# A change to a kernel

A Trainium2 kernel in raw Bass. Each change is traced through the code before it is run; then its result is given, and at the end why.

## The inputs

From the reference program:

~~~python
D_MODEL = 1024
BATCH = 1
SEQ = 256
DEPTH = 1
HGRN_EXPAND = 128
HGRN_WIDTH = D_MODEL
HGRN_HEADS = HGRN_WIDTH // HGRN_EXPAND
HGRN_HEAD_V = HGRN_WIDTH // HGRN_HEADS
HGRN_CHUNK = 16
POOL_WINDOWS = (2, 4, 8, 16)
POOL_GROUPS = len(POOL_WINDOWS)
POOL_WIDTH = D_MODEL
POOL_GROUP_DIM = POOL_WIDTH // POOL_GROUPS
D_FF = 4 * D_MODEL
IN_COLS = 4 * HGRN_WIDTH + POOL_WIDTH + 2 * D_MODEL
DEEPNORM_ALPHA = (2.0 * DEPTH) ** 0.25
DEEPNORM_BETA = (8.0 * DEPTH) ** -0.25
LN_EPS = 1e-5
RMS_EPS = 1e-6
N_MEM = 256
EPS = 1e-6
NEG = -1e30
ROPE_THETA = 10000.0
MOBA_HEADS = 8
MOBA_HD = 64
MOBA_WIDTH = MOBA_HEADS * MOBA_HD
MOBA_BLOCK = 256
MOBA_TOPK = 3
Q_CHUNK = 128
GMLP_GROUPS = 8
GMLP_GD = 64
GMLP_WIDTH = GMLP_GROUPS * GMLP_GD
GMLP_CHUNK = 128
N_BRANCH = 2
IN_COLS_2 = 3 * MOBA_WIDTH + 2 * GMLP_WIDTH + N_BRANCH * D_MODEL
XA_HEADS = 4
XA_HD = 128
XA_WIDTH = XA_HEADS * XA_HD
PEER_HEADS = 8
PEER_NKEYS = 128
PEER_N = PEER_NKEYS * PEER_NKEYS
PEER_DQ = 256
def setup_inputs(seed=0):
    out = dict(first_inputs(seed))
    for name, value in second_inputs(seed + 1).items():
        if name != "x":
            out[name + "_2"] = value
    return out
def setup_inputs(seed=0):
    import zlib
    import numpy as np
    out = dict(_drawn_inputs(seed))
    spreads = {}
    factors = {'lb_logits': 3.216,
     'hgrn_norm_g': 3.805,
     'norm_mix_g_2': 4.353,
     'gmlp_norm_g_2': 6.915,
     'norm_xa_g_2': 8.0,
     'norm_mem_g_2': 8.0,
     'norm_ffn_g_2': 27.84,
     'final_g_2': 31.91}
    for name, (base, spread) in spreads.items():
        noise = np.random.default_rng([zlib.crc32(name.encode()), seed]).standard_normal(out[name].shape)
        drawn = base * np.exp(spread * noise) if base else spread * noise
        out[name] = __import__('jax').numpy.asarray(drawn.astype(out[name].dtype))
    for name, factor in factors.items():
        out[name] = (out[name] * factor).astype(out[name].dtype)
    return out
~~~

## The kernel

This version passes the check below. Parts that the changes do not touch are left out, as marked.

~~~python
from contextlib import ExitStack
import numpy as np
import concourse.bass as bass
import concourse.mybir as mybir
P = 128
T = 256
MT = T // P
D = 1024
DC = D // P
HEADS = 8
CH = 16
NCH = T // CH
# ... lines 13 to 17 left out
PH, NK, TOPK = 8, 128, 16
# ... lines 19 to 35 left out
BLOCK, RING, GROUPS = {}, {}, {}
# ... lines 37 to 41 left out
WIDE, WBLOCKS = {}, {}
_w = 0
for _n, _k in [("i", 2), ("wo", 2), ("down", 8), ("wo2", 2), ("xo", 1)]:
    WIDE[_n], WBLOCKS[_n] = _w, _k
# ... lines 46 to 82 left out
        self.eng, self.sem, self.n, self.dyn = eng, sem, 0, 0
        self.met = None
    def do(self, ins):
        ins.then_inc(self.sem, 1)
        self.n += 1
    def sync(self):
        self.wait(self.sem, self.dyn + self.n)
# ... lines 90 to 113 left out
def build(nc, weights, vecs, consts, xT, x, mem, rows, gws, gbs, subkeys, experts, out):
    ctx = ExitStack()
    with ctx:
# ... lines 117 to 131 left out
        def sem(name):
            return ctx.enter_context(nc.semaphore(name))
# ... lines 134 to 138 left out
        ident, ones = C("ident"), C("ones")
        raw = [unit(f"raw{s}", s, [P, DC, 256]) for s in range(4)]
        w_lo = [unit(f"w_lo{s}", s, [P, DC, 256], F32R) for s in range(4)]
        w_hi = [unit(f"w_hi{s}", 4 + s, [P, DC, 256], F32R) for s in range(4)]
# ... lines 143 to 145 left out
        opA, opB = pair("opA", 8, DC), pair("opB", 10, DC)
        both_C = unit("both_C", 12, [P, 2, DC, T], F32R)
        opC = both_C[:, 0, :, :], both_C[:, 1, :, :]
        XF = unit("XF", 14, [P, DC, T])
# ... lines 150 to 172 left out
        XR = unit("XR", 23, [P, MT, D])
# ... lines 174 to 199 left out
        MA = unit("MA", 9, [P, DC, T])
# ... lines 201 to 205 left out
        H4 = unit("H4", 10, [P, DC, T])
        PQW = {j: unit(f"PQW{j}", u, [P, DC, 256])
# ... lines 208 to 215 left out
        for n, u in enumerate((1, 2, 5, 6, 12)):
# ... lines 217 to 230 left out
        R = {u: unit(f"R{u}", u, [P, 2 * D]) for u in sorted(_uses)}
# ... lines 232 to 234 left out
        YO = unit("YO", 17, [P, MT, D])
# ... lines 236 to 252 left out
        coef = small("coef", [P, 2, TOPK])
# ... lines 254 to 265 left out
        psum = ctx.enter_context(nc.psum_tensor("ps", [P, 8, 512], F32))
        def bank(r):
            return psum[:, r % 2, :]
        def aux(a):
            return psum[:, 2 + a % 2, :]
# ... lines 271 to 277 left out
        def aux_bank(name, j):
            if name == "h4Ta":
                return psum[:, 4 + j, :]
            if name == "ln1T" and j >= 2:
                return psum[:, 4 + j, :]
            return psum[:, 2 + j, :] if name in TURNED and j >= 2 else aux(AUX[name] + j)
        def up_banks(s):
            return psum[:, 4 + 2 * (s % 2):6 + 2 * (s % 2), :]
# ... lines 286 to 288 left out
        def wait_query(eng, j, m):
            if m:
                eng.wait_ge(gemm_done, half_end(PQ0 + j))
            else:
                eng.wait_ge(half_done, 5 + j)
            return bank(RING["pq"] + QUERIES.index((j, m)))[:, 0:T]
        raw_ready = [sem(f"raw_ready{s}") for s in range(4)]
# ... lines 296 to 301 stand in the diff
        wide_drained = sem("wide_drained")
        aux_drained = [sem(f"aux_drained{s}") for s in range(2)]
        small_in, vec_in, x_in, xr_in, mem_in = sem("small_in"), sem("vec_in"), [sem("x_in0"), sem("x_in1")], sem("xr_in"), sem("mem_in")
        rows_in, gml_in, sk_in, rows2_in = (
            sem("rows_in"), sem("gml_in"), sem("sk_in"), sem("rows2_in"))
        dve_step, act_step, pool_step = sem("dve_step"), sem("act_step"), sem("pool_step")
        lb_diff, lb_exp = sem("lb_diff"), sem("lb_exp")
# ... lines 309 to 335 left out
        fin_x, fin_sq, fin_ms, fin_sd, fin_r, fin_y, fin_z, stored = (
            sem("fin_x"), sem("fin_sq"), sem("fin_ms"), sem("fin_sd"), sem("fin_r"), sem("fin_y"),
            sem("fin_z"), sem("stored"))
        def group(eng, stage, j):
            eng.wait_ge(gemm_done, group_end(stage, j))
            return bank(RING[stage] + j)
        def drain(ins, stage, j):
            ins.then_inc(drained[(RING[stage] + j) % 2], 1)
        def wait_drained(eng, stage, j):
            r = RING[stage] + j
            eng.wait_ge(drained[r % 2], r // 2 + 2)
        def wide(eng, stage, n):
            eng.wait_ge(gemm_done, half_end(BLOCK[stage] + WBLOCKS[stage] * (n // 2 + 1) - 1))
            return psum[:, 4 + n, :]
        def wait_wide(eng, stage, n):
            eng.wait_ge(wide_drained, WIDE[stage] + n)
# ... lines 352 to 354 left out
        def has_hi(eng, name, j):
            eng.wait_ge(split_hi, SPLIT[name] + j + 1)
        def has_lo(eng, name, j):
            eng.wait_ge(split_lo, SPLIT[name] + j + 1)
# ... lines 359 to 382 left out
        def wait_row(eng, it, k):
            if not isinstance(it, int):
                n = LOOPED[0] * TOPK + k
                eng.wait_ge(row_in[UNIT_OF[n]], (it - LOOPED[0]) * 16 + 16 * NTH[n])
                return R[UNIT_OF[n]]
            n = it * TOPK + k
            eng.wait_ge(row_in[UNIT_OF[n]], 16 * NTH[n])
            return R[UNIT_OF[n]]
# ... lines 391 to 394 left out
        def _(sp):
            def load_x(h):
                sp.dma_start(XF[:, 4 * h:4 * h + 4, :], xT[:, 4 * h:4 * h + 4, :]).then_inc(x_in[h], 16)
            def load(b, s, after=None):
                if after is not None:
                    sp.wait_ge(gemm_done, after)
                sp.dma_start(raw[s][:, :, :].rearrange("p a b -> p (a b)"),
# ... lines 402 to 418 stand in the diff
                    load(i * 4 + (4 + s), s, i * 8 + half_end(s))
            def load_query(j):
                sp.dma_start(PQW[j][:, :, :].rearrange("p a b -> p (a b)"), weights[PQ0 + j]
                             ).then_inc(pq_in[j], 16)
            load(BLOCK["xq"] + 1, (BLOCK["xq"] + 1) % 4, half_end(BLOCK["wo2"] + 1))
            sp.wait_ge(m2_ready, 4)
            load_query(2)
            load_query(3)
            for j in range(2):
                load(BLOCK["xo"] + j, (BLOCK["xo"] + j) % 4, half_end(BLOCK["wo2"] + 2 + j))
            load_query(6)
            load_query(7)
            for j in range(2):
# ... lines 432 to 442 stand in the diff
            def take(s, ready):
                pe.wait_ge(lo_ready, ready)
                return w_hi[s], w_lo[s]
            def free_bank(r):
                pe.wait_ge(drained[r % 2], r // 2 + 1)
            def parts(w, op):
                return ((w[0], op[1]), (w[1], op[0]), (w[0], op[0]))
            def across(dst, w, op, ks, first=True, last=True, k0=0):
                for c in range(2):
                    for i in ks:
                        for n, (a, b) in enumerate(parts(w, op)):
                            mm = pe.matmul(dst[:, c * T:(c + 1) * T], a[:, i, c * P:(c + 1) * P],
                                           b[:, k0 + i, :],
                                           start=(first and c == 0 and i == ks[0] and n == 0),
                                           stop=(last and i == ks[-1] and n == 2),
                                           skip_group_check=True)
                return mm
            def down(dst, w, op, ks, first=True, last=True, k0=0):
                for m in range(MT):
                    for i in ks:
                        for n, (a, b) in enumerate(parts(w, op)):
                            mm = pe.matmul(dst[:, m * 256:(m + 1) * 256],
                                           b[:, k0 + i, m * P:(m + 1) * P], a[:, i, :],
                                           start=(first and m == 0 and i == ks[0] and n == 0),
                                           stop=(last and i == ks[-1] and n == 2),
                                           skip_group_check=True)
                return mm
            def halves_of(kind, dst, s, op, ready, need=None, first=True, last=True, k0=0, mid=None):
                for h in range(2):
# ... lines 472 to 474 left out
                    if need:
                        has_lo(pe, *need[h])
                    kind(dst, w, op, range(4 * h, 4 * h + 4), first and h == 0, last and h == 1, k0
                         ).then_inc(gemm_done, 1)
            def one(stage, j, op, kind, need=None, mid=None):
                r, b = RING[stage] + j, BLOCK[stage] + j
                free_bank(r)
                halves_of(kind, bank(r), b % 4, op, half_end(b, 0), need, mid=mid)
            def query(j, m, hs=(0, 1)):
                i, b = QUERIES.index((j, m)), PQ0 + j
                r = RING["pq"] + i
                w = raw[b % 4] if j < 2 else PQW[j]
                for h in hs:
                    if h == 0:
                        free_bank(r)
                        pe.wait_ge(*((raw_ready[b % 4], 16 * (b // 4 + 1)) if j < 2 else (pq_in[j], 16)))
                    if j == 0:
                        wait_aux(pe, ("h4Ta", "h4Tb")[m], h)
                    for c in range(2):
                        for k in range(4 * h, 4 * h + 4):
                            mm = pe.matmul(bank(r)[:, c * P:(c + 1) * P], w[:, k, c * P:(c + 1) * P],
                                           H4[:, k, m * P:(m + 1) * P], start=(c == 0 and k == 0),
                                           stop=(k == 7), skip_group_check=True)
                    if m:
                        mm.then_inc(gemm_done, 1)
# ... lines 500 to 511 left out
            def wide_groups(stage, op, name=None, mid=None):
                for g in range(2):
                    if mid and g == 1:
                        mid()
                    for k in range(WBLOCKS[stage]):
                        b = BLOCK[stage] + WBLOCKS[stage] * g + k
                        for h in range(2):
                            w = take(b % 4, half_end(b, h))
                            if name and g == 0:
                                has_lo(pe, name, 2 * k + h)
                            for m in range(MT):
                                for i in (2 * h, 2 * h + 1):
                                    for n, (a, o) in enumerate(parts(w, op)):
                                        mm = pe.matmul(
                                            psum[:, 4 + 2 * g + m, :], o[:, 4 * k + i, m * P:(m + 1) * P],
# ... lines 527 to 529 left out
                                            skip_group_check=True)
# ... lines 531 to 533 left out
                            mm.then_inc(gemm_done, 1)
            def first_of(name):
                return ((name, 1), (name, 3))
            def halves(stage, j, op, kind, need=None):
                b = BLOCK[stage] + j
                for h in range(2):
                    r = RING[stage] + 2 * j + h
                    w = take(b % 4, half_end(b, h))
                    if need and h == 0:
                        has_lo(pe, need, 1)
                    free_bank(r)
                    kind(bank(r), w, op, range(4 * h, 4 * h + 4), k0=-4 * h).then_inc(gemm_done, 1)
            def free_aux(name, j=0):
                a = AUX[name] + j
                if name == "h4Ta":
                    wait_wide(pe, "xo", 1 + j)
# ... lines 550 to 552 left out
            def transposes(name, j, pieces):
                dst = free_aux(name, j)
                for n, src in enumerate(pieces):
                    mm = pe.transpose(dst[:, n * P:(n + 1) * P], src, ident)
                mm.then_inc(aux_done, 1)
            def to_across(name, src, j):
                transposes(name, j, [src[:, m, c * P:(c + 1) * P] for c in (2 * j, 2 * j + 1)
                                     for m in range(MT)])
            pe.wait_ge(zeros_in, 1)
# ... lines 562 to 568 stand in the diff
                one("q", j, opA, across)
            wide_groups("i", opA)
            def ke_turn(n):
                m, q = n // 2, n % 2
                if n == 0:
                    pe.wait_ge(small_in, 16)
                    pe.wait_ge(ke2_ready, 1)
                transposes("kT", n, [KE2[:, 4 * q + h, m * P:(m + 1) * P] for h in range(4)])
            def scores(n):
                m, q = n // 2, n % 2
                dst = free_aux("sc", n)
                for h in range(4):
                    t = slice(m * P, (m + 1) * P)
# ... lines 582 to 584 left out
            def cross(n):
                m, q = n // 2, n % 2
                dst = free_aux("sx", n)
                for h in range(4):
                    t = slice(m * P, (m + 1) * P)
# ... lines 590 to 592 left out
            def intra(q):
# ... lines 594 to 596 left out
                for h in range(4 * q, 4 * q + 4):
                    dst = psum[:, 4 + h // 2, (h % 2) * T:(h % 2 + 1) * T]
                    for m in range(MT):
                        mm = pe.matmul(dst[:, m * P:(m + 1) * P], VN[:, m, h, :], PT[:, m, h, :],
                                       start=(h % 2 == 0 and m == 0), stop=True,
                                       skip_group_check=True)
                mm.then_inc(intra_done, 1)
            def before(c):
# ... lines 605 to 608 left out
                for h in range(HEADS):
                    t0 = (h % 2) * T + c * PAIR
                    mm = pe.matmul(psum[:, 4 + h // 2, t0:t0 + PAIR], S[:, c % 2, h, :],
                                   Q[:, h, c * PAIR:(c + 1) * PAIR], start=False, stop=True,
                                   skip_group_check=True)
                if c == NPAIR - 1:
                    mm.then_inc(o_done, 1)
            def adds(c):
                rows_ = slice(PAIR * (c % 4), PAIR * (c % 4) + PAIR)
                for half in range(2):
                    dst = free_aux("U", 2 * c + half)
                    for h in range(4):
                        mm = pe.matmul(dst[:, h * P:(h + 1) * P], KN[rows_, c // 4, 4 * half + h, :],
                                       VN[rows_, c // 4, 4 * half + h, :], start=True, stop=True)
                    mm.then_inc(aux_done, 1)
            one("pv", 0, opA, across)
            ke_turn(0)
            ke_turn(1)
            one("pv", 1, opA, across)
            ke_turn(2)
            ke_turn(3)
            one("pv", 2, opA, across)
            scores(0)
            scores(1)
            one("pv", 3, opA, across)
            scores(2)
            scores(3)
            one("og", 0, opA, across)
            cross(0)
            cross(1)
            one("og", 1, opA, across)
            cross(2)
            cross(3)
            one("og", 2, opA, across)
# ... lines 643 to 645 left out
            for n in range(1, NPAIR):
                st, j = [("og", 3), ("ga", 0), ("ga", 1), ("ga", 2), ("ga", 3), ("gb", 0),
                         ("gb", 1)][n - 1]
                one(st, j, opA, across, mid=lambda: before(n))
                if n < NPAIR - 1:
                    adds(n)
            one("gb", 2, opA, across)
# ... lines 653 to 660 left out
            one("gb", 3, opA, across, mid=lambda: head_sums(1).then_inc(aux_done, 1))
            def pool_groups(h):
                b = BLOCK["pool"]
                w = take(b % 4, half_end(b, h))
                for g in (2 * h, 2 * h + 1):
                    has_lo(pe, "pooled", g)
                    r = RING["pool"] + g
                    free_bank(r)
                    mm = across(bank(r), w, opB, range(2 * g, 2 * g + 2))
                mm.then_inc(gemm_done, 1)
# ... lines 671 to 701 left out
            def up_block(s, ready, need=None):
                dst = up_banks(s)
                for h in range(2):
# ... lines 705 to 713 left out
                    mm.then_inc(gemm_done, 1)
# ... lines 715 to 757 left out
            def att_values(a):
# ... lines 759 to 762 left out
                for h in range(4):
# ... lines 764 to 766 left out
                    pe.matmul(o, V2[:, 0, vs], ATT[:, h, 0:T], start=True, stop=False,
                              skip_group_check=True)
# ... lines 769 to 808 left out
            def side_half(stage, op, g, m, k, h):
# ... lines 810 to 812 left out
                for i in (2 * h, 2 * h + 1):
                    for n, (a, o) in enumerate(parts(w, op)):
                        mm = pe.matmul(psum[:, 4 + 2 * m + g, :], o[:, 4 * k + i, m * P:(m + 1) * P],
# ... lines 816 to 818 left out
                                       skip_group_check=True)
                if m:
                    mm.then_inc(gemm_done, 1)
# ... lines 822 to 827 left out
            def both_sides(stage, op, name):
                nk = WBLOCKS[stage]
                for k in range(nk):
                    b = BLOCK[stage] + k
                    for h in range(2):
                        w = take(b % 4, half_end(b, h))
                        has_lo(pe, name, 2 * k + h)
                        for m in range(MT):
                            for i in (2 * h, 2 * h + 1):
                                for n, (a, o) in enumerate(parts(w, op)):
                                    mm = pe.matmul(psum[:, 4 + 2 * m, :], o[:, 4 * k + i, m * P:(m + 1) * P],
# ... lines 839 to 841 left out
                                                   skip_group_check=True)
                        mm.then_inc(gemm_done, 1)
# ... lines 844 to 850 left out
            def cross_query(m, pieces):
                r = RING["xq"] + m
                for k, h in pieces:
# ... lines 854 to 864 left out
                    if m:
                        mm.then_inc(gemm_done, 1)
# ... lines 867 to 871 left out
            def cross_scores(m, n):
# ... lines 873 to 875 left out
                for h in (2 * n, 2 * n + 1):
                    mm = pe.matmul(psum[:, 4 + 2 * m + n, (h % 2) * T:(h % 2 + 1) * T],
                                   QX[:, h, m * P:(m + 1) * P], KX[:, h, :], start=True, stop=True)
                mm.then_inc(quad_done, 1)
            def cross_turn(m, n):
                pe.wait_ge(att_p, 3 + 2 * m + n)
                for h in range(2):
                    for s in range(2):
                        mm = pe.transpose(psum[:, 4 + 2 * m + n, (2 * h + s) * P:(2 * h + s + 1) * P],
                                          XS[:, m, 2 * n + h, s * P:(s + 1) * P], ident)
# ... lines 886 to 919 left out
            has_lo(pe, *values_parts(0))
            side("xo", AXo, 0, 0)
            query_turn(1)
            side("xo", AXo, 1, 0)
# ... lines 924 to 935 left out
            has_lo(pe, *values_parts(1))
            side("xo", AXo, 0, 1)
            side("xo", AXo, 1, 1)
# ... lines 939 to 941 left out
            def sums(it, g):
                m = it // 8
                pe.wait_ge(dg_ready, 8 * it + g + 1)
                for k in range(*PICKS[it][g]):
                    rows_ = wait_row(pe, it, k)
                    for n in range(2):
                        mm = pe.matmul(psum[:, 4 + 2 * m + n, :], DIAG[:, k, :],
                                       rows_[:, D + n * 512:D + (n + 1) * 512],
                                       start=(it % 8 == 0 and k == 0), stop=True,
                                       skip_group_check=True)
# ... lines 952 to 973 left out
                    if g == 3:
                        head_scores(*one_)
                    if two_ and g in (3, 4):
                        query(*two_, (g - 3,))
                    if two_ and g == 6:
                        head_scores(*two_)
# ... lines 980 to 1003 stand in the diff
            def evac(stage, j, dst, func, further=True):
                pb = group(act, stage, j)
                drain(act.activation(dst, v3(pb, 2), func), stage, j)
                if further:
                    ahead(BLOCK[stage] + j + 3)
            def hi_of(j, src, op):
                act.activation(two(op, j)[0], src, ACT.Copy).then_inc(split_hi, 1)
            def hi_turned(name, j, op, gain=None):
                pa = batch(act, name, j)
                if gain is None:
                    return act.activation(two(op, j)[0], v3(pa, 2), ACT.Copy).then_inc(split_hi, 1)
                for c in (2 * j, 2 * j + 1):
                    g = vec[:, VEC[gain] + c:VEC[gain] + c + 1]
                    src = pa[:, (c % 2) * T:(c % 2 + 1) * T]
                    ins = act.activation(op[0][:, c, :], src, ACT.Copy, scale=g)
# ... lines 1019 to 1025 stand in the diff
            for j in range(4):
                evac("f", j, FK[:, 2 * j:2 * j + 2, :], ACT.Sigmoid)
            act.wait_ge(f_ready, 1)
            act.activation(KE[:, :, :], FK[:, :, :], ACT.Ln).then_inc(logf_ready, 1)
            for j in range(2):
                evac("q", j, Q[:, 2 * j:2 * j + 2, :], ACT.Silu)
            act.wait_ge(g_ready, 1)
# ... lines 1033 to 1038 left out
            ahead(14)
            for j in range(4):
                evac("pv", j, PV[:, 2 * j:2 * j + 2, :], ACT.Copy)
                for n in (2 * j, 2 * j + 1) if j < 2 else ():
                    pa = batch(act, "kT", n)
                    drain_aux(act.activation(KN[:, n // 2, 4 * (n % 2):4 * (n % 2) + 4, :], v3(pa, 4),
                                             ACT.Copy), "kT", n)
            def after_chunks():
                act.wait_ge(o_done, 1)
                act.activation(SQ[:, :, :, :].rearrange("p h m t -> p (h m t)"),
                               psum[:, 4:8, :].rearrange("p a b -> p (a b)"), ACT.Square
# ... lines 1050 to 1054 left out
            for st_, dst in (("og", OG), ("ga", GA), ("gb", GB)):
# ... lines 1056 to 1058 left out
                for j in range(4):
# ... lines 1060 to 1062 left out
                    if (st_, j) == ("gb", 2):
                        act.wait_ge(o_var, 1)
                        act.activation(st16[:, :], st16[:, :], ACT.Sqrt).then_inc(o_std, 1)
                        has_lo(act, "pooled", 3)
                        act.dma_start(XR[:, :, :], x.rearrange("(m p) d -> p m d", p=P)
# ... lines 1068 to 1076 left out
            ahead(31)
            st.sync()
            act.activation(mrs[:, :], msq[:, :], ACT.Copy).then_inc(mem_sq, 1)
# ... lines 1080 to 1082 left out
            for j in range(4):
                ahead(31 + j)
                act.wait_ge(m_ready, j + 1)
                hi_of(j, AM[:, j], opA)
            for j in range(4):
                hi_turned("memT", j, opB, "memg")
                ahead(35 + min(j, 1))
            ahead(BLOCK["wo"] + 5)
            act.wait_ge(ln_var, 1)
            act.activation(rst[:, :], rst[:, :], ACT.Sqrt).then_inc(ln_std, 1)
            ahead(BLOCK["wo"] + 6)
            for j in range(4):
                act.wait_ge(ln_op, j + 1)
                hi_of(j, LT[:, j % 2], opC)
                if j == 1:
                    evac("xka", 0, KX[:, 0:2, :], ACT.Copy, further=False)
                    ahead(BLOCK["up"] + 2)
            r0, b0 = RING["up"], BLOCK["up"]
            with act.Fori(0, 4) as i:
                for s in range(4):
                    act.wait_ge(gemm_done, i * 8 + half_end(b0 + s))
                    act.activation(US[:, s % 2], up_banks(s)[:, :, 0:T], ACT.Copy).then_inc(up_copied, 1)
                    b = b0 + s + 3
                    upper(b % 4, i * 16 + 16 * (b // 4 + 1), halves_=(0,))
# ... lines 1107 to 1111 left out
                    act.activation(HT[0][:, bass.ds(i * 8 + 2 * s, 2), :], RL[:, s % 2], ACT.Square
                                   ).then_inc(split_hi, 1)
                    upper(b % 4, i * 16 + 16 * (b // 4 + 1), halves_=(1,))
            split_to[0] += 16
            ahead(BLOCK["down"] + 4)
            act.wait_ge(x_res, 2)
            act.dma_start(LNR[:, :, :], rows[2:4, :].partition_broadcast(P)).then_inc(rows_in, 16)
            ahead(BLOCK["xkb"])
# ... lines 1120 to 1126 left out
            def scaled(n):
                act.wait_ge(rms_rst, n)
                act.activation(XN[:, 1, :], XR[:, 1, :], ACT.Copy, scale=rst[:, 1:2]).then_inc(rms_z, 1)
            act.wait_ge(gemm_done, half_end(BLOCK["down"] + 15))
# ... lines 1131 to 1167 left out
            def turned(a, n, src, dst):
                act.wait_ge(quad_done, n)
                act.activation(dst, src, ACT.Copy).then_inc(att_t, 1)
# ... lines 1171 to 1201 left out
            for j in range(4):
# ... lines 1203 to 1206 left out
                else:
                    act.wait_ge(gemm_done, half_end(BLOCK["ma"] + 1))
                    act.dma_start(LNR[:, :, :], rows[5:7, :].partition_broadcast(P)).then_inc(rows2_in, 16)
            ahead(BLOCK["wo2"] + 3)
            act.wait_ge(gemm_done, half_end(BLOCK["gm"] + 1))
            act.dma_start(SK[:, :, :], subkeys).then_inc(sk_in, 16)
            xq, xo = BLOCK["xq"], BLOCK["xo"]
# ... lines 1214 to 1225 left out
            def hi_side(m, q):
                act.activation(opB[0][:, 4 * q:4 * q + 4, m * P:(m + 1) * P],
                               v3(batch(act, *norm_turn(m, q)), 4), ACT.Copy).then_inc(split_hi, 1)
            def cross_rows(m):
                if m:
                    act.wait_ge(gemm_done, half_end(xq + 1))
# ... lines 1232 to 1234 left out
                drain(act.activation(QN[:, m, :], bank(RING["xq"] + m), ACT.Copy, scale=rst[:, m:m + 1]),
                      "xq", m)
            def cross_across(m):
                name = ("qTa", "qTb")[m]
                drain_aux(act.activation(QX[:, :, m * P:(m + 1) * P], v3(batch(act, name), 4), ACT.Copy), name)
# ... lines 1240 to 1249 left out
            def cross_turned(m, n):
                act.wait_ge(quad_done, 7 + 4 * m + n)
                act.activation(XT[:, 2 * n:2 * n + 2, :, m * P:(m + 1) * P],
                               psum[:, 4 + 2 * m + n, :].rearrange("p (h s t) -> p h s t", h=2, s=2),
                               ACT.Copy).then_inc(xt_second if n else att_t, 1)
            def values_hi(m):
                act.activation(AXo[0][:, :, m * P:(m + 1) * P], v3(batch(act, ("xpva", "xpvb")[m]), 4),
                               ACT.Copy).then_inc(split_hi, 1)
# ... lines 1258 to 1294 left out
            square_side("xo", 2, 0, 1)
# ... lines 1296 to 1299 left out
            def head_scores(j, m):
                name = scores_of(j, m)
                act.wait_ge(xn_r, 3 + m)
                drain_aux(act.activation(SC[:, m, 2 * j:2 * j + 2, :], v3(batch(act, *name)[:, 0:T], 2),
                                         ACT.Copy, scale=rst[:, m:m + 1]), *name)
# ... lines 1305 to 1313 left out
            def diagonals(it, g):
# ... lines 1315 to 1320 left out
                for k in range(k0, k1):
                    ins = act.activation(DIAG[:, k, :], ident, ACT.Copy, scale=coef[:, par, k:k + 1])
# ... lines 1323 to 1326 left out
            def queries(j, m):
                drain(act.activation(QP[:, :, m * P:(m + 1) * P], v3(wait_query(act, j, m), 2), ACT.Copy),
# ... lines 1329 to 1342 left out
            square_side("xo", 3, 1, 0)
            activate(0, 1)
            square_side("xo", 4, 1, 1)
# ... lines 1346 to 1358 left out
            def square(m, part, cs):
                return act.activation(YO[:, m, cs], XR[:, m, cs], ACT.Square, scale=float(D) ** -0.5,
# ... lines 1361 to 1364 left out
            for it in range(1, 15):
                one_, two_ = pass_queries(it)
                late_ = pass_queries(it - 1)[1] if it > 1 else (0, 1)
                for g in range(8):
# ... lines 1369 to 1381 left out
                    if it == 14 and g == 0:
                        act.wait_ge(fin_x, 1)
                        square(0, 0, slice(0, D)).then_inc(fin_sq, 1)
# ... lines 1385 to 1389 left out
            for part in range(2):
                act.wait_ge(fin_x, 2 + part)
                ins = square(1, part, slice(512 * part, 512 * part + 512))
                if part == 0:
                    st.do(ins)
            ins.then_inc(fin_sq, 1)
# ... lines 1396 to 1401 stand in the diff
            for s in range(2):
                dve.engine_nop().then_inc(drained[s], 1)
            dve.memset(PT[:, 0, 0:2, :], 0.0).then_inc(zeros_in, 1)
            st.do(dve.memset(PT[:, 0, 2:HEADS, :], 0.0))
            st.do(dve.memset(PT[:, 1, :, :], 0.0))
            dve.wait_ge(zeros_in, 1)
            def lower(j, src, op, name):
                has_hi(dve, name, j)
                hi, lo = two(op, j)
                return dve.tensor_tensor(lo, src, hi, ALU.subtract)
# ... lines 1412 to 1416 left out
            def lo_turned(name, batch_, j, op, gain=None):
# ... lines 1418 to 1420 left out
                else:
                    has_hi(dve, name, j)
                    for c in (2 * j, 2 * j + 1):
                        ins = dve.scalar_tensor_tensor(
                            out=op[1][:, c, :], in0=pa[:, (c % 2) * T:(c % 2 + 1) * T],
                            scalar=V(gain, c), in1=op[0][:, c, :], op0=ALU.mult, op1=ALU.subtract)
# ... lines 1427 to 1430 left out
            def low_half(w, ready, h):
                ks = slice(4 * h, 4 * h + 4)
                dve.wait_ge(hi_ready, ready)
                dve.tensor_tensor(w_lo[w][:, ks, :], raw[w][:, ks, :], w_hi[w][:, ks, :],
                                  ALU.subtract).then_inc(lo_ready, 1)
            low_to = [0]
            def ahead_low(b):
                while low_to[0] < min(b, BLOCK["pq"] - 1):
                    low_to[0] += 1
                    for h in range(2):
                        low_half(low_to[0] % 4, half_end(low_to[0], h), h)
# ... lines 1442 to 1452 stand in the diff
            l0, l1 = vec[:, VEC["lb0"]:VEC["lb0"] + 8], vec[:, VEC["lb1"]:VEC["lb1"] + 8]
            st.then(dve.tensor_tensor(lbx[:, :], l0, l1, ALU.max))
            st.do(dve.tensor_tensor(lbd[:, 0:8], l0, lbx[:, :], ALU.subtract))
            dve.tensor_tensor(lbd[:, 8:16], l1, lbx[:, :], ALU.subtract).then_inc(lb_diff, 1)
            dve.wait_ge(lb_exp, 1)
            st.then(dve.tensor_tensor(lb[:, :], lbd[:, 0:8], lbd[:, 8:16], ALU.add))
            st.then(dve.reciprocal(lb[:, :], lb[:, :]))
            st.then(dve.tensor_tensor(lb[:, :], lb[:, :], lbd[:, 0:8], ALU.mult))
            st.then(dve.tensor_scalar(lbx[:, :], lb[:, :], -1.0, 1.0, ALU.mult, ALU.add))
            for j in range(4):
                ahead_low(2 + j)
                wait_drained(dve, "f", j)
                for h in (2 * j, 2 * j + 1):
                    ins = dve.tensor_scalar(FK[:, h, :], FK[:, h, :], lbx[:, h:h + 1], lb[:, h:h + 1],
                                            ALU.mult, ALU.add)
# ... lines 1468 to 1473 left out
            def values(j):
                g, m = j // 2, j % 2
                dve.tensor_copy(VN[:, m, 4 * g:4 * g + 4, :], v3(wide(dve, "i", j), 4)
                                ).then_inc(wide_drained, 1)
            for h in range(HEADS):
                ins = dve.tensor_tensor_scan(G[:, h, :], C("reset"), KE[:, h, :], 0.0, ALU.mult, ALU.add)
# ... lines 1480 to 1483 left out
            st.then(dve.tensor_scalar(FK[:, :, :], FK[:, :, :], -1.0, 1.0, ALU.mult, ALU.add))
# ... lines 1485 to 1487 left out
            dve.tensor_tensor(ke4, g4[:, :, CH - 1:CH].broadcast_to([P, HEADS * NCH, CH]), g4,
                              ALU.subtract).then_inc(kd_ready, 1)
# ... lines 1490 to 1508 left out
            for q in range(2):
                hs = slice(4 * q, 4 * q + 4)
# ... lines 1511 to 1540 left out
            for q in range(2):
                hs = slice(4 * q, 4 * q + 4)
# ... lines 1543 to 1548 left out
            def state(c):
                par = c % 2
                ahead_low(20 + c)
                for half in range(2):
                    a = AUX["U"] + 2 * c + half
# ... lines 1554 to 1616 left out
            drain_aux(dve.tensor_tensor(DG[:, :, :], ident.rearrange("p (a b) -> p a b", a=1)
# ... lines 1618 to 1674 left out
            def norm(stage, n):
                for j in range(4):
# ... lines 1677 to 1689 left out
                    dve.scalar_tensor_tensor(out=xs, in0=xs, scalar=ALPHA, in1=sums_,
                                             op0=ALU.mult, op1=ALU.add).then_inc(wide_drained, 1)
# ... lines 1692 to 1697 left out
                dve.tensor_scalar(rst[:, :], mv[:, :, 1], LN_EPS, None, ALU.add).then_inc(ln_var, 1)
# ... lines 1699 to 1706 left out
                if stage == "down":
                    for m in range(MT):
                        dve.scalar_tensor_tensor(
                            out=XR[:, m, :], in0=XR[:, m, :], scalar=rst[:, m:m + 1], in1=LNR[:, 1, :],
                            op0=ALU.mult, op1=ALU.add).then_inc(x_new, 1)
# ... lines 1712 to 1743 left out
            with st.loop(0, 4, 4) as i:
                for s in range(4):
# ... lines 1746 to 1750 left out
                    dve.wait_ge(split_hi, i * 4 + (SPLIT["h"] + s + 1))
                    dve.wait_ge(split_lo, i * 4 + (SPLIT["h"] + s))
                    st.then(dve.tensor_tensor(RQ[:, s % 2], RL[:, s % 2], RL[:, s % 2], ALU.mult))
                    cs = bass.ds(i * 8 + 2 * s, 2)
# ... lines 1755 to 1763 left out
            def rms(n):
# ... lines 1765 to 1767 left out
                dve.tensor_scalar(rst[:, :], ssq[:, :, 0] if n == 1 else rst[:, :], 1.0 / D, RMS_EPS,
                                  ALU.mult, ALU.add).then_inc(rms_ms, 1)
# ... lines 1770 to 1784 left out
            for stage, dst in (("q2", QR), ("k2", KR)):
                for j in range(2):
# ... lines 1787 to 1791 left out
                    drain(dve.tensor_tensor(dst[:, j, 1, :], R1[:, 1, :], R2[:, 0, :], ALU.add), stage, j)
# ... lines 1793 to 1879 left out
            def residual_side(stage, n, m, g):
                if stage == "wo2" and g == 0:
                    dve.wait_ge(gemm_done, half_end(BLOCK["wo2"] + 1))
                elif m:
                    dve.wait_ge(gemm_done, half_end(BLOCK["wo2"] + 3 if stage == "wo2" else BLOCK["xo"] + g))
# ... lines 1885 to 1887 left out
                dve.tensor_tensor(xs, xs, psum[:, 4 + 2 * m + g, :], ALU.add).then_inc(wide_drained, 1)
                wait_wide(dve, stage, n)
            def gain_side(row, m, g):
                cs = slice(512 * g, 512 * g + 512)
                dve.tensor_tensor(XN[:, m, cs], XR[:, m, cs], LNR[:, row, cs], ALU.mult).then_inc(xn_gain, 1)
# ... lines 1893 to 1899 left out
            def lo_side(m, q):
# ... lines 1901 to 1903 left out
                drain_aux(dve.tensor_tensor(opB[1][sl], v3(pa, 4), opB[0][sl], ALU.subtract), *norm_turn(m, q))
# ... lines 1905 to 1923 left out
            def values_lo(m):
# ... lines 1925 to 1928 left out
                drain_aux(dve.tensor_tensor(AXo[1][:, :, ts], v3(pa, 4), AXo[0][:, :, ts], ALU.subtract), name)
# ... lines 1930 to 1932 left out
            xq, xo = BLOCK["xq"], BLOCK["xo"]
# ... lines 1934 to 1968 left out
            residual_side("xo", 2, 0, 1)
# ... lines 1970 to 2004 left out
            def top_c(it, more=True):
                b16 = [P, 16, 16]
                st.do(dve.tensor_copy(tif[:, :, :], ti[:, :, :]))
                st.then(dve.tensor_tensor(
                    cand[:, :, :], tv[:, 0, :].rearrange("p (a b) -> p a b", b=1).broadcast_to(b16),
                    tv[:, 1, :].rearrange("p (a b) -> p a b", a=1).broadcast_to(b16), ALU.add))
# ... lines 2011 to 2020 left out
            def top_e_(it, ks=slice(0, 16)):
                st.then(dve.tensor_scalar(cp[:, 1, ks], cp[:, 0, ks], 15, None, ALU.bitwise_and))
                st.then(dve.tensor_scalar(cp[:, 0, ks], cp[:, 0, ks], 4, None, ALU.logical_shift_right))
                st.then(dve.tensor_copy(cpf[:, :, ks], cp[:, :, ks]))
# ... lines 2025 to 2032 left out
            def index(it, ks):
                dve.scalar_tensor_tensor(out=row_of(IDX, it)[:, ks], in0=ef[:, 0, ks], scalar=float(NK), in1=ef[:, 1, ks],
                                         op0=ALU.mult, op1=ALU.add).then_inc(idx_ready, 1)
            def top_g(it):
                st.then(dve.tensor_reduce(ef[:, :, :].rearrange("p q a -> p (q a)"), eq3, AX, ALU.add))
                index(it, slice(0, 16))
            def top_decode(it, ks):
                top_e_(it, ks)
                b8 = [P, 8, 16]
                for q in range(2):
                    st.do(dve.tensor_tensor(
                        eq0[:, q, ks, :], C("iota").rearrange("p (a b) -> p a b", a=1).broadcast_to(b8),
                        cpf[:, q, ks].rearrange("p (a b) -> p a b", b=1).broadcast_to(b8), ALU.is_equal))
                st.sync()
                for q in range(2):
                    st.do(dve.tensor_tensor(
                        eq0[:, q, ks, :], eq0[:, q, ks, :],
                        tif[:, q, :].rearrange("p (a b) -> p a b", a=1).broadcast_to(b8), ALU.mult))
                st.sync()
                for q in range(2):
                    st.do(dve.tensor_reduce(ef[:, q, ks], eq0[:, q, ks, :], AX, ALU.add))
                st.sync()
                index(it, ks)
# ... lines 2056 to 2059 left out
            def dot_rows(it, g):
                m, par = half_and_column(it)
                for k in range(*picks(it, g)):
                    rows_ = wait_row(dve, it, k)
                    dve.tensor_tensor_reduce(
                        out=rows_[:, 0:D], in0=rows_[:, 0:D], in1=XN[:, m, :], scale=1.0,
                        scalar=0.0, op0=ALU.mult, op1=ALU.add,
                        accum_out=dots[:, par, k:k + 1]).then_inc(dot_done, 1)
            def coefs(it, g):
                ks, par = slice(*picks(it, g)), half_and_column(it)[1]
# ... lines 2070 to 2078 stand in the diff
            st.then(dve.max_index(cp[:, 0, 0:8], cv[:, 0:8], cflat))
            top_decode(0, slice(0, 8))
            values_lo(1)
            st.then(dve.match_replace(sW[:, :], cv[:, 0:8], cflat, LOWEST))
            top_d(0, False)
            top_decode(0, slice(8, 16))
            top_h(0)
# ... lines 2086 to 2088 left out
            residual_side("xo", 3, 1, 0)
            coefs(0, 0)
            dot_rows(0, 1)
            residual_side("xo", 4, 1, 1)
# ... lines 2093 to 2206 left out
                st.met = None
            for g in range(8):
                dot_rows(14, g)
                if g == 1:
                    dve.wait_ge(fin_sq, 1)
                    dve.tensor_scalar(rst[:, 0:1], ssq[:, 0, 0:1], RMS_EPS, None, ALU.add).then_inc(fin_ms, 1)
# ... lines 2213 to 2219 stand in the diff
                    st.then(dve.reciprocal(rst[:, 0:1], rst[:, 0:1]))
                    dve.scalar_tensor_tensor(out=YO[:, 0, :], in0=XR[:, 0, :], scalar=rst[:, 0:1],
                                             in1=LNR[:, 0, :], op0=ALU.mult, op1=ALU.mult).then_inc(fin_y, 1)
            last = len(PICKS[15]) - 1
            for g in range(last + 1):
                dot_rows(15, g)
# ... lines 2226 to 2238 stand in the diff
            dve.wait_ge(fin_sq, 2)
            dve.tensor_scalar(rst[:, 1:2], ssq[:, 1, 0:1], ssq[:, 1, 1:2], RMS_EPS, ALU.add, ALU.add
                              ).then_inc(fin_ms, 1)
            dve.wait_ge(fin_x, 3)
            st.do(dve.tensor_tensor(XN[:, 1, halves_[1]], XR[:, 1, halves_[1]], LNR[:, 0, halves_[1]], ALU.mult))
            dve.wait_ge(fin_sd, 2)
# ... lines 2245 to 2247 left out
            dve.tensor_scalar(YO[:, 1, 0:512], XN[:, 1, 0:512], rst[:, 1:2], None, ALU.mult).then_inc(fin_y, 1)
        @block.gpsimd
        def _(pool):
# ... lines 2251 to 2253 left out
            def free_slot(n):
# ... lines 2255 to 2258 left out
                elif OPENED[n][1] is not None:
                    pool.wait_ge(gemm_done, OPENED[n][1])
# ... lines 2261 to 2272 left out
def kernel(**inputs):
# ... lines 2274 to 2285 left out
    c = lambda n: slice(n * 1024, (n + 1) * 1024)
# ... lines 2287 to 2302 left out
    weights = np.concatenate(pieces)
    assert weights.shape[0] == NBLOCKS
# ... lines 2305 to 2313 left out
    put("ident", np.eye(P))
# ... lines 2315 to 2330 left out
    arrays = {
        "weights": weights, "vecs": vecs, "consts": con,
# ... lines 2333 to 2345 left out
~~~

## The check

Each version is built for the chip and then run in the instruction-level simulator with its race detector on. The run must end, and the outputs must be finite and agree with the reference within bounds. A version can fail by a data race, a semaphore race, a deadlock, NaN or inf, wrong values, a read of memory that it has not written, or a refusal by the build. The simulator fills memory that was never written with NaN and refuses most reads of bytes that still belong to an earlier tile. The race detector takes semaphore waits and drains, with what follows from them, as order. Queue order serves between TensorE's matmuls and transposes, except in the row-tile case below; on another engine it does not order a compute instruction's write after an earlier compute instruction's read, whatever the distance. It also counts as data races, when nothing orders them, two engines on one PSUM bank and 32-partition quadrant, reads included; two matmuls from different row tiles of one tiling mode into one bank and quadrant; and two Pool instructions in which different Q7 cores both read or both write the same 16 partitions, the cores being counted from each operand's start partition. A wait on an engine's compute instruction covers its earlier compute instructions. Most reads of SBUF or PSUM bytes last written under another tensor's name are refused, padding included.

## Change 1, to the kernel above

~~~diff
--- before.py
+++ after.py
@@ -296,6 +296,7 @@
         hi_ready, lo_ready = sem("hi_ready"), sem("lo_ready")
         split_hi, split_lo = sem("split_hi"), sem("split_lo")
         first_in, gemm_done = sem("first_in"), sem("gemm_done")
+        first_hi, first_lo, second_in = sem("first_hi"), sem("first_lo"), sem("second_in")
         zeros_in, rows_first = sem("zeros_in"), sem("rows_first")
         drained = [sem(f"drained{s}") for s in range(2)]
         aux_done = sem("aux_done")
@@ -402,17 +403,18 @@
                              weights[b] if isinstance(b, int) else
                              weights[bass.ds(b, 1)].rearrange("a p n -> (a p) n")
                              ).then_inc(raw_ready[s], 16)
+            def load_half(b, h, signal):
+                sp.dma_start(raw[b][:, 4 * h:4 * h + 4, :].rearrange("p a b -> p (a b)"),
+                             weights[b][:, 1024 * h:1024 * h + 1024]).then_inc(signal, 16)
             load_x(0)
-            half = DC // 2 * 256
-            sp.dma_start(raw[0][:, 0:4, :].rearrange("p a b -> p (a b)"), weights[0][:, 0:half]
-                         ).then_inc(first_in, 16)
-            sp.dma_start(raw[0][:, 4:8, :].rearrange("p a b -> p (a b)"), weights[0][:, half:]
-                         ).then_inc(raw_ready[0], 16)
+            load_half(0, 0, first_in)
             load_x(1)
+            load_half(0, 1, raw_ready[0])
+            load_half(1, 0, second_in)
+            load_half(1, 1, raw_ready[1])
             sp.dma_start(vec[:, :], vecs).then_inc(vec_in, 16)
-            load(1, 1)
+            load(2, 2)
             sp.dma_start(con[:, :], consts).then_inc(small_in, 16)
-            load(2, 2)
             load(3, 3)
             with sp.Fori(0, BLOCK["xq"] // 4) as i:
                 for s in range(4):
@@ -432,11 +434,10 @@
                 load(PQ0 + j, (PQ0 + j) % 4, half_end(BLOCK["xq"] + j))
                 load_query(4 + j)
             sp.wait_ge(fin_y, 1)
+            wait_row(sp, 15, 15)
             sp.dma_start(out[0:P, :], YO[:, 0, :]).then_inc(stored, 16)
             sp.wait_ge(fin_y, 2)
             sp.dma_start(out[P:2 * P, 0:512], YO[:, 1, 0:512]).then_inc(stored, 16)
-            sp.wait_ge(fin_z, 1)
-            sp.dma_start(out[P:2 * P, 512:D], YO[:, 1, 512:D]).then_inc(stored, 16)
             sp.wait_ge(stored, 48)
         @block.tensor
         def _(pe):
@@ -562,7 +563,16 @@
             for n in range(11):
                 pe.matmul(psum[:, 7, 0:T], PT[:, 0, 0, :], PT[:, 0, 0:2, :].rearrange("p a b -> p (a b)"),
                           start=True, stop=True, skip_group_check=True)
-            one("f", 0, opA, across, (("x", 0), ("x", 1)))
+            free_bank(RING["f"])
+            for p in range(4):
+                if p % 2 == 0:
+                    pe.wait_ge(first_lo, p // 2 + 1)
+                    has_lo(pe, "x", p // 2)
+                else:
+                    pe.wait_ge(lo_ready, p // 2 + 1)
+                mm = across(bank(RING["f"]), (w_hi[0], w_lo[0]), opA, (2 * p, 2 * p + 1), p == 0, p == 3)
+                if p % 2:
+                    mm.then_inc(gemm_done, 1)
             for j in range(1, 4):
                 one("f", j, opA, across)
             for j in range(4):
@@ -980,24 +990,41 @@
             for it in range(7, 15):
                 for g in range(8):
                     sums(it, g)
+                    if it == 9 and g == 0:
+                        pe.wait_ge(wide_drained, WIDE["xo"] + 4)
+                        for n in range(2):
+                            pe.matmul(psum[:, 6 + n, :], ident, XR[:, 1, 512 * n:512 * n + 512],
+                                      start=False, stop=True, skip_group_check=True)
             for g in range(len(PICKS[15]) - 1):
                 sums(15, g)
         @block.scalar
         def _(act):
             st = Steps(act, act_step)
-            def upper(s, in_at, first=False, halves_=(0, 1)):
+            def upper(s, in_at, halves_=(0, 1)):
                 for h in halves_:
-                    if h or not first:
-                        act.wait_ge(raw_ready[s], in_at)
-                    else:
-                        act.wait_ge(first_in, 16)
+                    act.wait_ge(raw_ready[s], in_at)
                     act.activation(w_hi[s][:, 4 * h:4 * h + 4, :], raw[s][:, 4 * h:4 * h + 4, :],
                                    ACT.Copy).then_inc(hi_ready, 1)
-            split_to = [-1]
+            def upper_quarter(p):
+                ks = slice(2 * p, 2 * p + 2)
+                act.activation(w_hi[0][:, ks, :], raw[0][:, ks, :], ACT.Copy
+                               ).then_inc(hi_ready if p % 2 else first_hi, 1)
+            act.wait_ge(first_in, 16)
+            upper_quarter(0)
+            upper_quarter(1)
+            act.wait_ge(x_in[1], 16)
+            act.activation(opA[0][:, 4:8, :], XF[:, 4:8, :], ACT.Copy).then_inc(split_hi, 1)
+            act.wait_ge(raw_ready[0], 16)
+            upper_quarter(2)
+            upper_quarter(3)
+            act.wait_ge(second_in, 16)
+            act.activation(w_hi[1][:, 0:4, :], raw[1][:, 0:4, :], ACT.Copy).then_inc(hi_ready, 1)
+            upper(1, 16, halves_=(1,))
+            split_to = [1]
             def ahead(b):
                 while split_to[0] < min(b, BLOCK["pq"] - 1):
                     split_to[0] += 1
-                    upper(split_to[0] % 4, 16 * (split_to[0] // 4 + 1), split_to[0] == 0)
+                    upper(split_to[0] % 4, 16 * (split_to[0] // 4 + 1))
             def upper_half(b, h):
                 split_to[0] = b
                 upper(b % 4, 16 * (b // 4 + 1), halves_=(h,))
@@ -1019,7 +1046,6 @@
                     if c % 2 == 0:
                         st.do(ins)
                 ins.then_inc(split_hi, 1)
-            ahead(1)
             act.wait_ge(lb_diff, 1)
             act.activation(lbd[:, :], lbd[:, :], ACT.Exp).then_inc(lb_exp, 1)
             ahead(2)
@@ -1396,6 +1422,8 @@
             last_root(1)
             act.wait_ge(fin_r, 1)
             act.activation(YO[:, 1, 512:D], XN[:, 1, 512:D], ACT.Copy, scale=rst[:, 1:2]).then_inc(fin_z, 1)
+            act.wait_ge(fin_z, 1)
+            act.dma_start(out[P:2 * P, 512:D], YO[:, 1, 512:D]).then_inc(stored, 16)
         @block.vector
         def _(dve):
             st = Steps(dve, dve_step)
@@ -1442,11 +1470,19 @@
             for h in range(2):
                 ks = slice(4 * h, 4 * h + 4)
                 dve.wait_ge(x_in[h], 16)
-                dve.tensor_copy(opA[0][:, ks, :], XF[:, ks, :]).then_inc(split_hi, 1)
+                if h == 0:
+                    dve.tensor_copy(opA[0][:, ks, :], XF[:, ks, :]).then_inc(split_hi, 1)
                 dve.wait_ge(split_hi, h + 1)
                 dve.tensor_tensor(opA[1][:, ks, :], XF[:, ks, :], opA[0][:, ks, :], ALU.subtract
                                   ).then_inc(split_lo, 1)
-                low_half(0, h + 1, h)
+                for p in (2 * h, 2 * h + 1):
+                    kq = slice(2 * p, 2 * p + 2)
+                    if p % 2 == 0:
+                        dve.wait_ge(first_hi, h + 1)
+                    else:
+                        dve.wait_ge(hi_ready, h + 1)
+                    dve.tensor_tensor(w_lo[0][:, kq, :], raw[0][:, kq, :], w_hi[0][:, kq, :], ALU.subtract
+                                      ).then_inc(lo_ready if p % 2 else first_lo, 1)
             ahead_low(1)
             dve.wait_ge(vec_in, 16)
             V = lambda n, c: vec[:, VEC[n] + c:VEC[n] + c + 1]
@@ -2070,9 +2106,6 @@
                 dve.wait_ge(gelu_done, it * 8 + (g + 1))
                 dve.tensor_tensor(coef[:, par, ks], act_d[:, par, ks], row_of(GW, it)[:, ks], ALU.mult
                                   ).then_inc(coef_ready, 1)
-            def added(m, cs):
-                return dve.tensor_tensor(XR[:, m, cs], XR[:, m, cs], psum[:, 4 + 2 * m:6 + 2 * m, :].rearrange(
-                    "p a b -> p (a b)")[:, cs], ALU.add)
             top_a(0)
             top_b(0)
             top_c(0, False)
@@ -2213,7 +2246,8 @@
                 coefs(14, g)
                 if g == 0:
                     dve.wait_ge(up_done, 128)
-                    added(0, slice(0, D)).then_inc(fin_x, 1)
+                    dve.tensor_tensor(XR[:, 0, :], XR[:, 0, :], psum[:, 4:6, :].rearrange("p a b -> p (a b)"),
+                                      ALU.add).then_inc(fin_x, 1)
                 if g == 3:
                     dve.wait_ge(rows2_in, 32)
                     dve.wait_ge(fin_sd, 1)
@@ -2226,13 +2260,10 @@
                 coefs(15, g)
             dve.wait_ge(up_done, 255)
             halves_ = (slice(0, 512), slice(512, D))
-            for cs in halves_:
-                st.do(added(1, cs))
             dve.wait_ge(coef_ready, 8 * 15 + last + 1)
-            st.sync()
-            for cs in halves_:
+            for n, cs in enumerate(halves_):
                 dve.scalar_tensor_tensor(out=XR[:, 1, cs], in0=R[UNIT_OF[255]][:, D + cs.start:D + cs.stop],
-                                         scalar=coef[:, 1, 15:16], in1=XR[:, 1, cs],
+                                         scalar=coef[:, 1, 15:16], in1=psum[:, 6 + n, :],
                                          op0=ALU.mult, op1=ALU.add).then_inc(fin_x, 1)
             dve.wait_ge(fin_x, 2)
             st.do(dve.tensor_tensor(XN[:, 1, halves_[0]], XR[:, 1, halves_[0]], LNR[:, 0, halves_[0]], ALU.mult))
~~~

### Trace

1. Hunks in order.
 - Semaphores `first_hi`, `first_lo`, `second_in` are added.
 - SP: `load_half` brings raw[0] in as halves on `first_in` and `raw_ready[0]`, and raw[1] on `second_in` and `raw_ready[1]`. `load(2, 2)` moves before the constants.
 - SP tail: `wait_row(sp, 15, 15)` is added and the third output DMA is removed.
 - PE head: `one("f", 0, ...)` becomes four quarter steps on `bank(RING["f"])`.
 - PE tail: at it 9, g 0, two matmuls add XR[:, 1] into banks 6 and 7.
 - ACT head: quarters of w_hi[0], the high part of x half 1 into opA[0][:, 4:8], then block 1; `split_to = [1]`; `ahead(1)` is removed.
 - ACT tail: the third output DMA after `fin_z`.
 - DVE head: only x half 0 is copied; w_lo[0] is made in quarters.
 - DVE tail: `added` goes away, and the last multiply-add takes psum[:, 6 + n, :] as in1.

2. Load counts. Previously `half = DC // 2 * 256` = 1024, and `load_half` uses the same 1024 columns for h 0 and 1. raw_ready[0] receives 16 once for block 0 and raw_ready[1] 16 once for block 1, so the later thresholds `16 * (b // 4 + 1)` keep their meaning. raw[1][:, 0:4] is read after `act.wait_ge(second_in, 16)`, and raw[1][:, 4:8] after `upper(1, 16, halves_=(1,))` waits for raw_ready[1]. Each signal has one DMA behind it at that value. Both halves are covered before they are read.

3. `hi_ready` and `lo_ready` counts. In `upper_quarter`, p 0 and 2 raise first_hi to 1 and 2, and p 1 and 3 raise hi_ready to 1 and 2. Block 1 then makes hi_ready 3 and 4. DVE waits for first_hi h + 1 or hi_ready h + 1, and raises first_lo for p 0 and 2 and lo_ready for p 1 and 3. `ahead_low(1)` then continues with block 1 at half_end 3 and 4. `split_to = [1]` makes the next `ahead(2)` do block 2, so nothing is done twice or skipped.

4. PE quarters. p 0 waits for first_lo 1 and split_lo 1; p 1 for lo_ready 1; p 2 for first_lo 2 and split_lo 2; p 3 for lo_ready 2. Chunks are (0,1), (2,3), (4,5), (6,7). start is true only at p 0, c 0, i 0, n 0. The second column half c 1 then finds its bits cleared and overwrites, as the Trainium skill's PSUM page states for a bank-wide clear. gemm_done rises at p 1 and p 3, two in all, which equals the two halves `one` gave. The sums are complete.

5. Splitting of x. Who raises `split_hi` now? On DVE, h 0 has:
 `dve.tensor_copy(opA[0][:, ks, :], XF[:, ks, :]).then_inc(split_hi, 1)`
 `dve.wait_ge(split_hi, h + 1)`
 and then the subtract that reads opA[0][:, 0:4]. On ACT there is:
 `act.wait_ge(x_in[1], 16)`
 `act.activation(opA[0][:, 4:8, :], XF[:, 4:8, :], ACT.Copy).then_inc(split_hi, 1)`.
 Question: can the wait for 1 at h 0 be met by the ACT increment?

6. ACT's predecessors up to that increment are first_in, two quarter copies, and x_in[1]. All of these come from SP's DMAs, and in the printed SP lines nothing between `load_x(0)` and `load_x(1)` waits for DVE. The ACT quarter copies raise first_hi and hi_ready and wait for nothing of DVE. So no edge leads from DVE's copy, or from DVE's wait, to ACT's increment.

7. Possible order: x_in[0] is late for DVE, or DVE is still in its PT memsets, while ACT finishes quarters 0 and 1 and the x half 1 copy. split_hi then reads 1 from ACT alone. DVE issues its copy, finds the value already 1, and starts the subtract with opA[0][:, 0:4] perhaps not yet landed. The Trainium skill's VectorE page says a same-engine read after write with no semaphore is not safe. In the earlier version both increments came from DVE with the h 0 wait between them, so the value 1 named one increment only. Now two unordered increments can meet the same wait.

8. For h 1 the wait is 2, which needs both increments, so the subtract there is ordered after ACT's copy. PE's `has_lo` rests on split_lo, raised by DVE only; it covers the DVE copy and, for half 1, the ACT copy through the wait for 2. The fault is confined to the wait at h 0.

9. The other places. PE at it 9: banks 6 + n were opened by `start=(it % 8 == 0 and k == 0)` at it 8 with m = 1, each over 512 columns, so start=False accumulates. ident as stationary gives XR itself. `pe.wait_ge(wide_drained, WIDE["xo"] + 4)` covers residual_side n 3 and 4, which wrote XR[:, 1]. The two matmuls raise nothing, so up_done stays at 255 for 16 * 16 - 1 rows, and the later sums carry it past them.

10. DVE tail. After up_done 255 it reads psum[:, 6 + n, :] as the only PSUM tensor, with R in SBUF as in0; that is legal. Its write of XR[:, 1] follows PE's read through the same wait. The removed `st.do` and `st.sync` go together, and Steps counts its own increments. fin_x still reaches 1, 2, 3. `coef` has its coef_ready wait.

11. Stores. `wait_row(sp, 15, 15)` waits for the last row's DMA, and nothing printed makes that row depend on SP's stores. The ACT DMA waits for fin_z 1, raised by the activation that writes YO[:, 1, 512:D]. stored has one wait, for 48, which only all three DMAs can meet. These close.

12. Weighing. Counts, banks and tail accumulation hold. The fault met first is the split_hi wait for 1 at the head of the kernel: DVE's and ACT's increments are unordered and either can satisfy it. With ordinary timing the x half 0 arrives first and values would come out right, so a numeric failure is less likely than the detector's report. The data race on opA[0][:, 0:4] is the consequence of the same wait. The forecast is a semaphore race.

Verdict before the run: it fails with a semaphore race (chance of passing: 12 in 100).

### Result

The version failed with a semaphore race.

~~~text
SemaphoreRace: Activation (I-6115) increments semaphore 106:split_hi from 1 to 2 and is not ordered after DVE (I-7819)'s wait for it >= 1, which can be met by DVE (I-7817) (incremented it to 1) and also by this update: on hardware the wait may pass after either.
~~~

## Trying a fix

Steps 5 to 7 found it: semaphore 106:split_hi, I-7817 is the h 0 copy, I-7819 the subtract's wait for 1, I-6115 ACT's copy. ACT's increment must follow DVE's; waiting on ACT for split_hi 1 supplies that and leaves every count and the copy's engine alone.

~~~diff
--- before.py
+++ after.py
@@ -1014,4 +1014,5 @@
             upper_quarter(1)
             act.wait_ge(x_in[1], 16)
+            act.wait_ge(split_hi, 1)
             act.activation(opA[0][:, 4:8, :], XF[:, 4:8, :], ACT.Copy).then_inc(split_hi, 1)
             act.wait_ge(raw_ready[0], 16)
~~~

ACT's new wait can be met only by DVE's copy, because ACT's own increment comes later in its queue. The increment to 2 then follows the one that DVE's wait for 1 counted. DVE's copy needs x_in[0] and its own zeros_in, nothing of ACT, so no cycle appears. Totals stay the same. The remaining risk is a second fault in the tail, in the matmuls at it 9 or the moved store, that this report hid. Chance of passing: 83 in 100.

The patched version passed the check.

The pass confirms that the head's wait for `split_hi` is now sound and that no later fault stood behind it in the simulator; the patched version was not run on a chip. The patch cures the fault with the one missing edge. It gives up an overlap: ACT's copy of x half 1, and all that ACT queues behind it, now waits for DVE's copy of half 0. The printed lines show no second place to mend.

## Why change 1 failed

The deciding rule is settled from the tools' source: an increment that a wait did not count is safe if it is ordered after that wait or after the increments that the wait counted. Before change 1 DVE made both copies, with the h 0 wait between them, so the second increment followed the wait.

A chip could be harmed on the reversed schedule: the low part of half 0 could be taken from high parts that have not landed. No version was run on a chip, so wrong values there were not shown.

The trace in hindsight. The forecast was right. Steps 5 to 7 decided it, and the message names the pair and the wait that they found. Step 8 rightly confines the fault to h 0, since a wait for 2 needs both increments. Step 3 used `half_end`, and steps 9 and 10 the `up_done` increments; the lines that define these are left out. The pass of the patched version, which keeps the quarter steps, the identity matmuls into banks 6 and 7 and the ACT store, settles those doubts for the simulator only.

To carry over. When a change moves one of several increments of a counting semaphore to another engine, check every wait for a lower value: unless the moved increment is ordered after that wait, or after the increment that the wait meant (as in the repair), it can stand in for that one.
